# Key-threshold bit search of the MLP stage spread over 48 units, with its count and bit words moved to PSUM

A Trainium2 kernel in raw Bass, reviewed for correctness before it was run.

## The reference

~~~python
import jax, jax.numpy as jnp
from jax import lax
import numpy as np
D_MODEL = 1024
BATCH = 1
SEQ = 1024
DEPTH = 2
N_HEADS_A = 8
HEAD_DIM = 64
WIDTH_A = N_HEADS_A * HEAD_DIM
N_IDX_HEADS = 8
IDX_DIM = 32
TOPK_MAX = 256
Q_BLOCK = 128
IDX_SCALE = (N_IDX_HEADS ** -0.5) * (IDX_DIM ** -0.5)
N_GROUPS_B = 8
GROUP_DIM_B = 64
WIDTH_B = N_GROUPS_B * GROUP_DIM_B
CHUNK = 128
IN_SPLITS = (WIDTH_A, HEAD_DIM, HEAD_DIM, N_IDX_HEADS * IDX_DIM, IDX_DIM, N_IDX_HEADS, WIDTH_B, WIDTH_B)
IN_WIDTH = WIDTH_A + 2 * HEAD_DIM + N_IDX_HEADS * IDX_DIM + IDX_DIM + N_IDX_HEADS + 2 * WIDTH_B
CONV_WIDTH = 31
D_FF = 4 * D_MODEL
ROPE_THETA = 10000.0
EPS = 1e-6
N_EVEN = (DEPTH + 1) // 2
N_ODD = DEPTH // 2
kernel_name = "hybrid_dsa_gmlp_conformer_block"
def rms_norm(x, g):
    xf = x.astype(jnp.float32)
    y = xf * lax.rsqrt(jnp.mean(xf * xf, axis=-1, keepdims=True) + EPS)
    return (y * g.astype(jnp.float32)).astype(x.dtype)
def rope(x, positions):
    d = x.shape[-1]
    half = d // 2
    inv_freq = ROPE_THETA ** (-jnp.arange(half, dtype=jnp.float32) * 2.0 / d)
    ang = positions.astype(jnp.float32)[..., None] * inv_freq
    cos = jnp.cos(ang)[:, :, None, :]
    sin = jnp.sin(ang)[:, :, None, :]
    xf = x.astype(jnp.float32)
    x1, x2 = xf[..., :half], xf[..., half:]
    out = jnp.concatenate([x1 * cos - x2 * sin, x2 * cos + x1 * sin], axis=-1)
    return out.astype(x.dtype)
def split_columns(z, sizes):
    outs, start = [], 0
    for s in sizes:
        outs.append(z[..., start:start + s])
        start += s
    return outs
def dsa_attention(q, k, v, qi, ki, wi):
    B, S = q.shape[0], q.shape[1]
    topk = min(TOPK_MAX, S // 4)
    nb = S // Q_BLOCK
    key_pos = jnp.arange(S)
    ki32 = ki.astype(jnp.float32)
    def to_blocks(a):
        return a.reshape((B, nb, Q_BLOCK) + a.shape[2:]).swapaxes(0, 1)
    def block_fn(args):
        blk, qb, qib, wib = args
        t = blk * Q_BLOCK + jnp.arange(Q_BLOCK)
        causal = key_pos[None, :] <= t[:, None]
        logits = jnp.einsum('bqhe,bse->bqhs', qib.astype(jnp.float32), ki32)
        score = jnp.einsum('bqh,bqhs->bqs', wib.astype(jnp.float32), jax.nn.relu(logits))
        score = jnp.where(causal[None], score, -jnp.inf)
        _, idx = lax.top_k(score, topk)
        k_sel = jax.vmap(lambda kk, ii: kk[ii])(k, idx)
        v_sel = jax.vmap(lambda vv, ii: vv[ii])(v, idx)
        valid = idx <= t[None, :, None]
        att = jnp.einsum('bqhd,bqkd->bqhk', qb.astype(jnp.float32),
                         k_sel.astype(jnp.float32)) * (HEAD_DIM ** -0.5)
        att = jnp.where(valid[:, :, None, :], att, -jnp.inf)
        p = jax.nn.softmax(att, axis=-1)
        out = jnp.einsum('bqhk,bqkd->bqhd', p, v_sel.astype(jnp.float32))
        return out.astype(qb.dtype)
    out = lax.map(block_fn, (jnp.arange(nb), to_blocks(q), to_blocks(qi), to_blocks(wi)))
    return out.swapaxes(0, 1).reshape(B, S, -1)
def spatial_gating(uv, g_v, w_s, b_s):
    B, S = uv.shape[0], uv.shape[1]
    u, vv = uv[..., :WIDTH_B], uv[..., WIDTH_B:]
    vv = rms_norm(vv, g_v)
    vv = vv.reshape(B, S // CHUNK, CHUNK, N_GROUPS_B, GROUP_DIM_B)
    w = w_s * jnp.tril(jnp.ones((CHUNK, CHUNK), dtype=w_s.dtype))[None]
    sv = jnp.einsum('gij,bcjgd->bcigd', w, vv) + b_s.T[None, None, :, :, None]
    return u * sv.reshape(B, S, WIDTH_B)
def even_layer(x, positions, g_norm, w_in, g_q, g_k, g_kidx, g_vb, w_s, b_s, w_out):
    B, S, _ = x.shape
    h = rms_norm(x, g_norm)
    z = h @ w_in
    q, k, v, qi, ki, wi, u, vb = split_columns(z, IN_SPLITS)
    q = rope(rms_norm(q.reshape(B, S, N_HEADS_A, HEAD_DIM), g_q), positions)
    k = rope(rms_norm(k, g_k)[:, :, None, :], positions)[:, :, 0]
    qi = rope(qi.reshape(B, S, N_IDX_HEADS, IDX_DIM), positions)
    ki = rope(rms_norm(ki, g_kidx)[:, :, None, :], positions)[:, :, 0]
    wi = wi * IDX_SCALE
    a_out = dsa_attention(q, k, v, qi, ki, wi)
    b_out = spatial_gating(jax.nn.gelu(jnp.concatenate([u, vb], axis=-1)), g_vb, w_s, b_s)
    return x + jnp.concatenate([a_out, b_out], axis=-1) @ w_out
def odd_layer(x, g_norm, w_pw1, w_dw, b_dw, g_conv, w_pw2):
    h = rms_norm(x, g_norm)
    z = h @ w_pw1
    y = z[..., :D_MODEL] * jax.nn.sigmoid(z[..., D_MODEL:])
    y = lax.conv_general_dilated(
        y, w_dw[:, None, :].astype(y.dtype), window_strides=(1,),
        padding=[(CONV_WIDTH - 1, 0)], dimension_numbers=('NWC', 'WIO', 'NWC'),
        feature_group_count=D_MODEL) + b_dw
    y = jax.nn.silu(rms_norm(y, g_conv))
    return x + y @ w_pw2
def channel_mixer(x, g_norm, w1, w2):
    h = rms_norm(x, g_norm)
    return x + jnp.square(jax.nn.relu(h @ w1)) @ w2
def setup_inputs(seed: int = 0) -> dict:
    key = jax.random.key(seed)
    ks = jax.random.split(key, 24)
    f32 = jnp.float32
    nrm = lambda k, shape, scale: jax.random.normal(k, shape, f32) * scale
    gain = lambda k, shape: 1.0 + 0.05 * jax.random.normal(k, shape, f32)
    x = jax.random.normal(ks[0], (BATCH, SEQ, D_MODEL), f32)
    offs = jax.random.randint(ks[1], (BATCH, 1), 0, 1024, dtype=jnp.int32)
    positions = (offs + jnp.arange(SEQ, dtype=jnp.int32)[None, :]).astype(jnp.int32)
    return {
        "x": x,
        "positions": positions,
        "ev_g_norm": gain(ks[2], (N_EVEN, D_MODEL)),
        "ev_w_in": nrm(ks[3], (N_EVEN, D_MODEL, IN_WIDTH), D_MODEL ** -0.5),
        "ev_g_q": gain(ks[4], (N_EVEN, HEAD_DIM)),
        "ev_g_k": gain(ks[5], (N_EVEN, HEAD_DIM)),
        "ev_g_kidx": gain(ks[6], (N_EVEN, IDX_DIM)),
        "ev_g_vb": gain(ks[7], (N_EVEN, WIDTH_B)),
        "ev_w_s": nrm(ks[8], (N_EVEN, N_GROUPS_B, CHUNK, CHUNK), 0.5 * CHUNK ** -0.5),
        "ev_b_s": 1.0 + nrm(ks[9], (N_EVEN, N_GROUPS_B, CHUNK), 0.05),
        "ev_w_out": nrm(ks[10], (N_EVEN, WIDTH_A + WIDTH_B, D_MODEL), (WIDTH_A + WIDTH_B) ** -0.5),
        "od_g_norm": gain(ks[11], (N_ODD, D_MODEL)),
        "od_w_pw1": nrm(ks[12], (N_ODD, D_MODEL, 2 * D_MODEL), D_MODEL ** -0.5),
        "od_w_dw": nrm(ks[13], (N_ODD, CONV_WIDTH, D_MODEL), CONV_WIDTH ** -0.5),
        "od_b_dw": nrm(ks[14], (N_ODD, D_MODEL), 0.01),
        "od_g_conv": gain(ks[15], (N_ODD, D_MODEL)),
        "od_w_pw2": nrm(ks[16], (N_ODD, D_MODEL, D_MODEL), D_MODEL ** -0.5),
        "ff_g_norm": gain(ks[17], (DEPTH, D_MODEL)),
        "ff_w1": nrm(ks[18], (DEPTH, D_MODEL, D_FF), D_MODEL ** -0.5),
        "ff_w2": nrm(ks[19], (DEPTH, D_FF, D_MODEL), 0.5 * D_FF ** -0.5),
    }
def reference(x, positions, ev_g_norm, ev_w_in, ev_g_q, ev_g_k, ev_g_kidx, ev_g_vb,
              ev_w_s, ev_b_s, ev_w_out, od_g_norm, od_w_pw1, od_w_dw, od_b_dw,
              od_g_conv, od_w_pw2, ff_g_norm, ff_w1, ff_w2):
    for layer in range(DEPTH):
        i = layer // 2
        if layer % 2 == 0:
            x = even_layer(x, positions, ev_g_norm[i], ev_w_in[i], ev_g_q[i], ev_g_k[i],
                           ev_g_kidx[i], ev_g_vb[i], ev_w_s[i], ev_b_s[i], ev_w_out[i])
        else:
            x = odd_layer(x, od_g_norm[i], od_w_pw1[i], od_w_dw[i], od_b_dw[i],
                          od_g_conv[i], od_w_pw2[i])
        x = channel_mixer(x, ff_g_norm[layer], ff_w1[layer], ff_w2[layer])
    return x
_drawn_inputs = setup_inputs
def setup_inputs(seed=0):
    import zlib
    import numpy as np
    out = dict(_drawn_inputs(seed))
    spreads = {}
    factors = {'ev_g_q': 8.0,
     'ev_g_k': 8.0,
     'ev_g_kidx': 5.064,
     'ev_g_vb': 7.143,
     'od_b_dw': 6.855,
     'ev_b_s': 4.107,
     'od_g_norm': 3.249,
     'od_g_conv': 3.043}
    for name, (base, spread) in spreads.items():
        noise = np.random.default_rng([zlib.crc32(name.encode()), seed]).standard_normal(out[name].shape)
        drawn = base * np.exp(spread * noise) if base else spread * noise
        out[name] = __import__('jax').numpy.asarray(drawn.astype(out[name].dtype))
    for name, factor in factors.items():
        out[name] = (out[name] * factor).astype(out[name].dtype)
    return out
~~~

## The kernel before

This version passed the check below.

Parts that the change does not touch are left out, as marked.

~~~python
from contextlib import ExitStack
import numpy as np
import concourse.bass as bass
from concourse import mybir
ALU = mybir.AluOpType
ACT = mybir.ActivationFunctionType
F32 = mybir.dt.float32
F32R = mybir.dt.float32r
I32 = mybir.dt.int32
BF16 = mybir.dt.bfloat16
AX_X = mybir.AxisListType.X
P = 128
SEQ = 1024
D = 1024
KT = D // P
HALF = 512
HT = HALF // P
HEADS, HD = 8, 64
IH, ID = 8, 32
TOPK = 256
ROUNDS = TOPK // 8
GROUPS, GD = 8, 64
IDX_SCALE = (IH ** -0.5) * (ID ** -0.5)
CONV = 31
EPS = 1e-6
K0, QI0, WI0, V0 = 0, 96, 352, 360
KH = HD // 2 + ID // 2
C0 = 424
CHUNK_COLS = [C0, 512, 512, 512]
KV, QC, UC, VC = range(4)
ORDER = ((KV, QC, UC, VC), (KV, UC, VC, QC))
NSTEP = 32
NEG = -1e30
TAKEN = -3e38
G_EV, G_FF0, G_OD, G_CONV, G_FF1, B_DW = range(6)
ZB = 16
WOUT, FF0, PW1, PW2, FF1 = ZB, ZB + 8, ZB + 72, ZB + 88, ZB + 96
EARLY = (2, 3, 6, 7)
SOLO = 2
NBLOCK = ZB + 160
STAGES = [("wout", 0, WOUT, 8), ("ff0", 0, FF0, 64), ("wout", 1, WOUT, 8), ("pw1", 0, PW1, 16),
          ("ff0", 1, FF0, 64), ("pw1", 1, PW1, 16),
          ("pw2", 0, PW2, 8), ("ff1", 0, FF1, 16 * SOLO), ("pw2", 1, PW2, 8), ("ff1", 1, FF1, 16 * SOLO)]
FIRST = {}
# ... lines 45 to 48 left out
NUNIT = _n
AHEAD = 3
NORM_AT, Q_AT = (3, 2), 6
CAT_AT = ((2, 5), (1, 4))
LAST_CAT_AT = 7
def cats_at(half, a):
    t, h = a // 8, a % 8
    found = [(t - 1, g) for g in range(2) if h == CAT_AT[half][g] and t % 4]
    if h == LAST_CAT_AT and t % 4 == 3:
        found.append((t, 0))
    return found
IN_FLIGHT = (4, 2)
KEYS_TURN = {(5, 3): 0, (6, 1): 1, (6, 7): 2, (7, 6): 3, (19, 1): 4, (20, 1): 5, (21, 1): 6, (22, 1): 7}
QI_TURN = {(7, 2): 2, (8, 6): 3, (20, 7): 4, (24, 0): 5}
LOGIT_PLAN = {8: 4, 9: 4, 10: 4, 11: 4, **{at: 3 for at in range(21, 31)}, 31: 2}
LATE = 6
QI_LATE = {25: 6, 27: 7}
TOPK_PLAN = {11: 1, 12: 1, 13: 1, 14: 1, 15: 1, 18: 1, 24: 1, 25: 1}
TOPK_BESIDE = (12, 13, 14, 15, 20, 21, 22, 23)
LEFT_OUT = P // 8
assert sum(TOPK_PLAN.values()) + len(TOPK_BESIDE) == LEFT_OUT
TOPK_ALONE = (26, 26, 27, 27, 28, 29, 30)
TOPK_BEHIND = [4 * LEFT_OUT + 2 * n for n in range(len(TOPK_ALONE), ROUNDS - LEFT_OUT)]
TOPK_HEADS = [n in (12, 14, 15, 16, 17, 18, 20, 21, 22) for n in range(64)]
assert sum(TOPK_HEADS) == len(TOPK_BEHIND)
STEPS_01 = 2 * (LEFT_OUT + ROUNDS)
KEY_TILES = (4, 5, 6, 7)
BY_SIGN = (6, 7)
KEY_BITS = 31
BIG = 2.0 ** 100
SMALLEST = 2.0 ** -126
NEXT_UP = 2.0 ** -24 * (1 + 2.0 ** -10)
KEY_AT = [0] + [1 + (at % 5 == 4) for at in range(26)] + [0] * 5
KEYS_DONE_AT = {27: 0, 28: 1, 29: 2, 30: 3}
assert sum(KEY_AT) == KEY_BITS
def keys_before(unit):
    return sum(KEY_AT[:unit])
X_SQUARES = {9: (0, 1), 10: (2, 3, 4), 11: (5, 6, 7)}
SPATIAL_AT = {(14, -1): 0, (15, -1): 1, (16, -1): 2, (19, -1): 3, (26, 0): 4, (27, 2): 5, (28, 2): 6, (29, -1): 7}
Q_FIRST = (29, -1)
SLOTS_AT = {(29, 2): 0, (29, 5): 1, (30, 0): 2, (30, 3): 3, (30, 6): 4, (31, 0): 5, (31, 3): 6, (31, 6): 7}
QI_ROTATE = {4: 2, 6: 3, 19: 4, 20: 5, 27: 6, 28: 7}
Q_ROTATE = {8: 0, 11: 1, 29: 2, 31: 3}
LOGIT_TILES = [(t, h, c0, min(c0 + HALF, P * (t + 1))) for t in range(2, 8) for h in range(IH)
               for c0 in range(0, P * (t + 1), HALF)]
def chunk_of(s):
    return ORDER[s // 16][s // 4 % 4]
def processed(s):
    return {3: 4, 4: 3}.get(s, s)
def step_of(c, t):
    return 16 * (t // 4) + 4 * ORDER[t // 4].index(c) + t % 4
def turned_at(half, a):
    if a in (32, 33, 34) and half:
        return 32 if a == 32 else None
    b = a - 2 if half else a - 1 if a <= HEADS else a - 3
    first = 32 * half if half or a <= HEADS else HEADS
    return b if first <= b < 32 * half + 32 else None
def summed_at(half, a):
    if a in (34, 35) and half:
        return 32 if a == 34 else None
    b = a - 3 if half else a - 2 if a <= HEADS + 1 else a - 4
    first = 32 * half if half or a <= HEADS + 1 else HEADS
    return b if first <= b < 32 * half + 32 else None
def slots_of(half):
    return range(32 * half, 32 * half + 36 - half)
def units_behind(s):
# ... lines 115 to 147 left out
TR = transposition_groups()
CATS = [n for key, n in TR.items() if key[0] == "cat"]
LOGITS = [0, 0, 0]
for _t in range(2, 8):
    LOGITS.append(LOGITS[-1] + IH * ((_t + 4) // 4))
UPS = {("ff0", 0): 0, ("ff0", 1): 32, ("ff1", 0): 64, ("ff1", 1): 64 + 8 * SOLO}
HIDDEN = 64 + 16 * SOLO
def chunks_of(stage):
    return range(SOLO if stage == "ff1" else 4)
PAIRED = range(SOLO, 4)
TERMS = 7
A11, A12, S1, S2, S3, A22, S4 = range(TERMS)
STAGE_STEPS = 4 * TERMS
PAIRED_STAGES = 2 * len(PAIRED)
PAIRED_STEPS = PAIRED_STAGES * STAGE_STEPS
READS = {A11: ((0, 0),), A12: ((0, 1),), S1: ((1, 0), (1, 1)), S2: ((0, 0),), S3: ((0, 0), (1, 0)), A22: ((1, 1),),
         S4: ((0, 1),)}
W_SUMS = (S1, S2, S3, S4)
B_SUMS = (S1, S2, S3, A22)
STARTS = (A11, A12, S1)
COPIED = (A11, S1, S2, A22)
W_AHEAD = 6
def term_of(g):
    return g // 4 % TERMS
W_LOADS = [(m, FF1 + 16 * PAIRED[2 * m // STAGE_STEPS // 2] + 8 * (2 * m // STAGE_STEPS % 2) + 2 * m % 4 + 4 * lower, late)
           for m in range(PAIRED_STEPS // 2) for lower, late in READS[term_of(2 * m)]]
W_SLOTS = 4
# ... lines 175 to 184 left out
SQUARE_AT = {(A12, 0): 4 * S1 + 3, (A12, 1): 4 * S2 + 3, (S3, 0): 4 * A22, (S3, 1): 4 * A22 + 2,
             (A22, 0): 4 * S4, (A22, 1): 4 * S4 + 2, (S4, 0): 4 * S4 + 3, (S4, 1): 4 * TERMS + 1}
SQUARES = sorted(SQUARE_AT, key=SQUARE_AT.get)
CONV_IN = {("ff0", 1): "conv0", ("ff1", 0): "conv1"}
CONSTS = 3
CONSTS_IN = 16 * 4
CREDIT = 2
CONV_BANK = 4
ON_POOL = {2: CONV}
CONV_ORDER = ([(k, ct) for group in ((0, 1, 2), (3, 4, 5), (6, 7)) for k in range(CONV) for ct in group],
              [(k, ct) for group in ((0, 1), (3, 4), (5, 6, 7)) for k in range(CONV) for ct in group
               if k >= ON_POOL.get(ct, 0)])
BANK_OF_TILE = ((0, 1, 2, 0, 1, 2, 0, 1), (0, 1, 0, 2, 0, 1, 2, 0))
CONV_UNITS = 48
POOL_TAPS = [(k, ct) for ct in ON_POOL for k in range(1, ON_POOL[ct])]
# ... lines 200 to 215 left out
SQUARED = (range(8), (0, 1, 3, 4, 2, 5, 6, 7))
SQUARED_AT = ([1] * 8, [0, 0, 1, 1, 1, 1, 2, 2])
# ... lines 218 to 228 left out
def build(nc, x_t, positions, inv_freq, weights, gains, g_head, g_vb, w_s, b_s, w_dw, out_t):
    with ExitStack() as ctx:
        base = (nc.sbuf_base + 31) // 32 * 32
        def put(name, at, shape, dt=F32):
            size = int(np.prod(shape[1:])) * 4
            return nc.alloc_sbuf_tensor_at(name, shape, dt, offset=base + at), at + size
        KB = 1024
# ... lines 236 to 248 left out
        inv_f, at_pos = put("inv_f", a, [P, KH])
        pos_i, _ = put("pos_i", at_pos, [P, 8], I32)
        k_stack, a = put("k_stack", a, [P, 4, HD], F32R)
        ki_stack, a = put("ki_stack", a, [P, 3, ID], F32R)
# ... lines 253 to 293 left out
        gh, at_half = put("gh", a, [P, HD + 2 * KH])
        minus_half, end_half = put("minus_half", at_half, [P, HEADS])
        wdw, a = put("wdw", a, [P, KT, CONV])
        assert end_half <= a
        small, a = put("small", a, [P, 176])
        at_sums = a
        sq_ring, a = put("sq_ring", a, [P, 2, HALF])
        sq_sum, a = put("sq_sum", a, [P, HALF])
        again = a
        qi_t0, a = put("qi_t0", again, [P, IH, P], F32R)
        qi_t1, _ = put("qi_t1", at_sums, [P, IH, P], F32R)
        qi_t = [None, None, qi_t0, qi_t1, qi_t0, qi_t1, qi_t6, qi_t7]
        qi_stack, a = put("qi_stack", a, [P, IH, 3, ID], F32R)
        ws, a = put("ws", a, [P, GROUPS, P])
        rope_tables, a = put("rope_tables", a, [P, 2, 8, KH])
        sin, cos = rope_tables[:, 0], rope_tables[:, 1]
        ki_t, a = put("ki_t", a, [P, SEQ], F32R)
        late_rope, _ = put("late_rope", a, [P, HALF])
        gvb, a = put("gvb", a, [P, HALF])
        end_z = a
        a_tok0, _ = put("a_tok0", again, [P, HALF])
        rms_bc, a = put("rms_bc", again, [P, HALF])
        tri_up, _ = put("tri_up", a, [P, P])
        diag_buf, a = put("diag_buf", a, [P, HALF])
        at_t_ring = a
        t_ring, a = put("t_ring", a, [P, 2, HALF])
        mask2, _ = put("mask2", a, [P, 3 * P])
        s_ring, a = put("s_ring", a, [P, 2, HALF])
        conv_bc, a = put("conv_bc", a, [P, HALF])
        c_sum, a = put("c_sum", a, [P, HALF])
        key_tmp, _ = put("key_tmp", a - 4 * KB, [P, SEQ])
        keys, at = put("keys", a, [P, 56])
        key_bits, _ = put("key_bits", at, [P, 2, 4], I32)
        tap_early, _ = put("tap_early", a, [P, 2, HALF])
        a_tok, a = put("a_tok", a, [P, HALF])
        rms_kept, _ = put("rms_kept", a, [P, HALF])
        b_f32, _ = put("b_f32", 0, [P, 2, KT, HALF])
        pair_hid, _ = put("pair_hid", 32 * KB, [P, 2, KT, HALF])
        h_second, _ = put("h_second", 136 * KB, [P, KT, HALF])
        h_first, at = put("h_first", 136 * KB + KT * (CONV - 1 + HALF) * 4, [P, KT, HALF])
        b_kept, at = put("b_kept", at, [P, 4, HALF])
        w_more, at = put("w_more", at_t_ring, [P, 2, 2, 4, P])
        w_sum, _ = put("w_sum", at, [P, 2, 2, 4, P])
        w_kept, _ = put("w_kept", at_sums, [P, 2, 2, 4, P])
        q_t1 = nc.alloc_sbuf_tensor_at("q_t1", [P, HEADS, P], F32R, offset=base + at_t_ring)
        q_t = [q_t0, q_t1]
        assert max(a + 2 * KB, end_z) + base <= nc.sbuf_usable_end, (a, end_z)
        x_kept = nc.dram_tensor("x_kept", (P, KT, HALF), F32)
        diag = diag_buf[:]
        def yflat(k, at):
            return y_buf[:, k, bass.ds(at, HALF)]
        def scaled_tap(n):
            return (tap_early if n < sum(PW1_POOL) else u_ring)[:, n % 2]
        def gflat(g, k):
            return gain[:, g, bass.ds(k, 1)]
        psum = nc.alloc_psum_tensor("psum", [P, 8, HALF], F32)
        (key_sign, key_less, key_over, key_count, key_low, key_high, key_reach, key_gap, key_at, key_value, key_base,
         key_turned) = (keys[:, 4 * n:4 * n + 4] for n in range(12))
        key_tie = keys[:, 48:56]
        key_marks = [psum[:, 4 + 2 * z:6 + 2 * z, :].rearrange("p b n -> p (b n)")[:, 0:P * (t + 1)]
                     for z, t in enumerate(BY_SIGN)]
        key_cand, key_cut = key_bits[:, 0], key_bits[:, 1]
        pos_f = small[:, 0:8]
        r_tok = small[:, 8:16]
        st_v, st_y, st_a = small[:, 16:20], small[:, 20:24], small[:, 24:28]
        top8 = [small[:, 28:36], small[:, 36:44]]
        row_sum = [small[:, 44:52], small[:, 52:60]]
        neg_max = small[:, 60:64]
        r_inv = small[:, 64:72]
        vsum = small[:, 72:74]
        st_k = small[:, 74:78].rearrange("p (a b) -> p a b", a=2)
        r_k = pool_var[:, 4:8].rearrange("p (a b) -> p a b", a=2)
        r_v = pool_var[:, 8:10]
        w_idx = [small[:, 80 + 8 * n:88 + 8 * n] for n in range(4)]
        r_q = small[:, 112:176].rearrange("p (t h) -> p t h", t=8)
        w_tile = [raw[:, n].rearrange("p (a k) n -> p a k n", a=2) for n in range(2)] + [w_more[:, n] for n in range(2)]
        x_slot = [[x_in[:, k] for k in range(KT)],
                  [x_in[:, 4 + k] for k in range(4)] + [b_tok[:, k, :] for k in range(4, KT)]]
        def sem(name):
            return ctx.enter_context(nc.semaphore(name))
        consts_in = sem("consts_in")
        rope_in = sem("rope_in")
        far_up = sem("far_up")
        early_in = [sem("early_in0"), sem("early_in1")]
        consts_up = sem("consts_up")
        rope_up = sem("rope_up")
        rope_arg = sem("rope_arg")
        x_in_full = [sem(f"x_in_full{n}") for n in range(KT)]
        gains_in = sem("gains_in")
        ws_up = sem("ws_up")
        qi_done = sem("qi_done")
        q_done = sem("q_done")
        landed = [sem("landed0"), sem("landed1")]
        hi_up = sem("hi_up")
# ... lines 388 to 466 left out
        PREPS = ["z0", "z1", "ff0_0", "pw1_0", "ff0_1", "pw1_1", "ff1_0", "ff1_1"]
        PREP = {name: n for n, name in enumerate(PREPS)}
        STATS = ["z0", "z1", "ff0_0", "pw1_0", "ff0_1", "conv0", "pw1_1", "ff1_0", "conv1", "ff1_1"]
        STAT = {name: n for n, name in enumerate(STATS)}
        BCS = [s for s in STATS if s[0] != "z"]
        BC = {name: n for n, name in enumerate(BCS)}
        OPERAND = {("ff0", 0): (h_buf, hid_buf), ("pw1", 0): (h_buf, None), ("ff0", 1): (hid_buf, h_buf),
# ... lines 474 to 538 left out
        def b_source(v, z):
            n, term = v // TERMS, v % TERMS
            if term in (A11, A12):
                return b_block(n, int(term == A12), 0)(z)
            if term == S4:
                return b_block(n, 1, 1)(z)
            return b_kept[:, 2 * z:2 * z + 2, :] if term in (S1, S2) else b_f32[:, 1, b_tiles(v, z), :]
        def hidden_tile(g):
            term, p = term_of(g), g % 4
            return pair_hid[:, int(term in (S1, S2, S3, S4)), 4 * (term in (S1, S3, A22)) + p, :]
        @block.sync
        def _(sp):
# ... lines 551 to 651 left out
        def _(pe):
# ... lines 653 to 843 left out
            def unit(m, slot, operand, ready=None, ready_at=0, logits=()):
                pe.wait_ge(lo_up, 32 + m + 1)
                if not isinstance(m, int) or m >= 4:
                    pe.wait_ge(unit_read, m - 3)
                for k in range(KT):
# ... lines 849 to 892 left out
            def mlp(stage, half, operand, hidden):
# ... lines 894 to 896 left out
                for q in chunks_of(stage):
# ... lines 898 to 902 left out
                    down = first + 16 * q + 8
                    if q == 3 and (stage, half) == ("ff0", 0):
                        units(down, 4, hidden, hid_lo, CREDIT + ups + 8 * q, ((1, lambda: queries(4)),))
                        for r in range(4):
# ... lines 907 to 911 left out
                    if late:
                        after = conv_rms_jobs(1)
                    elif q == 3 and (stage, half) == ("ff0", 1):
                        after = conv_rms_jobs(0)
                    units(down, 8, hidden, hid_lo, CREDIT + ups + 8 * q, after)
            for name, half, _, count in STAGES:
# ... lines 918 to 922 left out
                if name == "wout":
                    pe.wait_ge(cat_lo, 8 * (half + 1))
                    for m in range(8):
# ... lines 926 to 928 left out
                        else:
                            unit(first + m, m % 4, hid_buf, logits=logits)
                elif name in ("ff0", "ff1"):
                    mlp(name, half, *OPERAND[name, half])
                elif name == "pw1":
# ... lines 934 to 959 left out
        def _(pool):
# ... lines 961 to 984 left out
            T = nc.gpsimd.tensor_tensor
# ... lines 986 to 1077 left out
            def units(first, count, job=None, last=False, taps=None, taps_from=0):
                def group(i):
                    for r in range(4):
                        if not (last and isinstance(i, int) and i == count // 4 - 1 and r >= 4 - AHEAD):
                            split_main(first + 4 * i + r + AHEAD, (r + AHEAD) % 4)
                        if job:
# ... lines 1084 to 1121 left out
            for name, half, _, count in STAGES:
                first = FIRST[name, half]
                if name in ("ff0", "ff1"):
                    mlp(name, half, OPERAND[name, half][1])
                elif name == "pw1":
# ... lines 1127 to 1156 left out
        def _(act):
# ... lines 1158 to 1166 left out
            def square(n0, k, ring, src):
                n = n0 + k
                if not isinstance(n, int) or n >= 2:
                    wait_apart(act, prep_sum, n - 1, passed_s)
                nc.scalar.activation(ring, src, ACT.Square).then_inc(prep_sq, 1)
# ... lines 1172 to 1192 left out
            def evacuate(s):
# ... lines 1194 to 1199 left out
                if c == KV:
# ... lines 1201 to 1204 left out
                    if s:
                        act.wait_ge(z_read, s)
                    keys = src[:, K0:QI0].rearrange("p (a d) -> p a d", a=2)
                    for n, (at, d) in enumerate(((0, HD // 2), (HD // 2, ID // 2))):
                        nc.scalar.activation(junk[:, n * HD:n * HD + 2 * d].rearrange("p (a d) -> p a d", a=2),
                                             keys[:, :, at:at + d], ACT.Square, scale=r,
                                             accum_out=st_k[:, t % 2, n:n + 1])
                    nc.scalar.activation(v_tok[:, t, :], src[:, V0:V0 + HD], ACT.Copy, scale=r)
# ... lines 1213 to 1259 left out
            def split_main(m, slot, landings):
                if not isinstance(m, int) or m >= 4:
                    act.wait_ge(unit_up, m - 3)
                if isinstance(m, int) and m < 4:
                    act.wait_ge(z_up, NSTEP)
                act.wait_ge(landed[slot % 2], 16 * landings)
# ... lines 1266 to 1366 left out
            def units(first, count, job=None, last=False, unrolled=False, taps=None, taps_from=0):
                def group(i):
                    for r in range(4):
                        if not (last and isinstance(i, int) and i == count // 4 - 1 and r >= 4 - AHEAD):
                            split_main(first + 4 * i + r + AHEAD, (r + AHEAD) % 4,
                                       15 + first // 2 + 2 * i + (r + AHEAD) // 2)
# ... lines 1373 to 1432 left out
            def key_unit(unit):
                if unit == 0:
                    act.wait_ge(key_signs_up, 1)
                    for t in BY_SIGN:
                        nc.scalar.activation(score[t][:], score[t][:], ACT.Copy,
                                             scale=key_sign[:, t - 4:t - 3]).then_inc(key_signed, 1)
                for n in range(keys_before(unit), keys_before(unit + 1)):
                    act.wait_ge(key_next, n + 1)
                    if n == 0:
                        act.wait_ge(key_signed, len(BY_SIGN))
                    for z, t in enumerate(BY_SIGN):
                        nc.scalar.activation(key_marks[z], score[t][:],
                                             ACT.Sign, bias=key_cand[:, t - 4:t - 3].bitcast(F32), scale=-1.0,
                                             accum_out=key_count[:, t - 4:t - 3]).then_inc(key_counted, 1)
            def mlp(stage, half, hidden, following):
                first, ups = FIRST[stage, half], UPS[stage, half]
                for q in chunks_of(stage):
                    def hidden_hi(i, r):
                        k = 4 * i + r
                        n = ups + 8 * q + k
                        act.wait_ge(unit_read, first + 16 * q + k + 1)
                        act.wait_ge(hid_lo, CREDIT + n - 1)
                        nc.scalar.activation(s_ring[:, r % 2], t_ring[:, r % 2], ACT.Square).then_inc(squared, 1)
                        wait_apart(act, squared, CREDIT + n + 1, passed_s)
                        nc.scalar.activation(flat(hidden, 0, k), s_ring[:, r % 2], ACT.Copy).then_inc(hid_hi, 1)
                    squares = None
                    if q == SOLO - 1 and (stage, half) == ("ff1", 0):
                        act.wait_ge(act_lo, CREDIT + 8)
                        squares = conv_squares(1)
                    if q == 0 and (stage, half) == ("ff1", 0):
                        done = sum(PW1_POOL + PW2_POOL)
                        units(first, 8, hidden_hi, taps=FF1_POOL[:8], taps_from=done)
                        units(first + 8, 8, taps=FF1_POOL[8:], taps_from=done + sum(FF1_POOL[:8]))
                        continue
                    if q == 3 and (stage, half) == ("ff0", 1):
                        squares = conv_squares(0)
                    if (stage, half) == ("ff0", 0) and q < 2:
                        units(first + 16 * q, 8, both(hidden_hi, lambda i, r: key_unit(16 * q + 4 * i + r)), unrolled=True)
                        units(first + 16 * q + 8, 8, lambda i, r: key_unit(16 * q + 8 + 4 * i + r), unrolled=True)
                        continue
                    late = q == SOLO - 1 and (stage, half) == ("ff1", 0)
                    units(first + 16 * q, 8, both(hidden_hi, squares), unrolled=late)
                    job = None
                    if q == chunks_of(stage)[-1]:
                        if (stage, half) == ("ff0", 0):
                            queries(4)
                        down = first + 16 * q + 8
                        job = both(final(down, half, *following) if following else None,
                                   swish(1, hid_buf) if (stage, half) == ("ff1", 0) else None)
                    units(first + 16 * q + 8, 8, job, last=(q == SOLO - 1 and (stage, half) == ("ff1", 1)))
            def keep_second(i, r):
                k = 4 * i + r
                nc.scalar.activation(h_second[:, k, :], flat(xt[1], None, k), ACT.Copy, scale=gflat(G_FF1, k)
                                     ).then_inc(h_second_up, 1)
            for name, half, _, count in STAGES:
                first = FIRST[name, half]
                if (name, half) == ("wout", 0):
                    attention(0)
                if (name, half) == ("wout", 1):
                    attention(1)
                if name == "wout" and half == 0:
                    prepare = final(first, half, "ff0_0", G_FF0, h_buf)
                    for m in range(9):
                        if m < 8:
                            split_main(m + AHEAD, (m + AHEAD) % 4, 15 + (m + AHEAD) // 2)
                            relu(late_logits(m)[0])
                        if m:
                            prepare((m - 1) // 4, (m - 1) % 4)
                        if m < 8:
# ... lines 1502 to 1528 left out
                else:
                    if (name, half) == ("ff0", 1):
                        act.wait_ge(y_up, CREDIT + 9)
                    if (name, half) == ("ff1", 0):
                        act.wait_ge(y_up, CREDIT + 18)
                    mlp(name, half, OPERAND[name, half][1],
                        {("ff0", 1): ("pw1_1", G_OD, hid_buf)}.get((name, half)))
            def split_weights(m):
                if m < 4:
# ... lines 1538 to 1566 left out
            def square_hidden(n, term, z):
                g = n * STAGE_STEPS + 4 * term + 2 * z
                at = 4 * (term in (S3, A22)) + 2 * z
                x = pair_hid[:, int(term in (S3, S4)), at:at + 2, :]
                if term == A22:
                    act.wait_ge(product_copied, reads_through(g + 1, True))
# ... lines 1573 to 1596 left out
        def _(dve):
            V = nc.vector
# ... lines 1599 to 1603 left out
            def rsqrt(dst, v, n):
                y, a = st_y[:, 0:n], st_a[:, 0:n]
                link(V.tensor_scalar(y.bitcast(I32), v.bitcast(I32), 1, None, ALU.logical_shift_right))
                link(V.tensor_scalar(y.bitcast(I32), y.bitcast(I32), -1.0, float(0x5F3759DF), ALU.mult, ALU.add))
                for step in range(3):
                    link(V.tensor_tensor(a, y, y, ALU.mult))
# ... lines 1610 to 1633 left out
            def add_squares(n, ring):
                dve.wait_ge(prep_sq, n + 1)
                if not isinstance(n, int) or n >= 1:
                    dve.wait_ge(prep_sum, n)
                V.tensor_tensor(sq_sum[:], sq_sum[:], sq_ring[:, ring], ALU.add).then_inc(prep_sum, 1)
# ... lines 1639 to 1675 left out
            TWO_PI = 2 * np.pi
# ... lines 1677 to 1679 left out
            MAGIC = 1.5 * 2 ** 23
# ... lines 1681 to 1762 left out
            def topk_maxima(z, tiles, done):
                if not isinstance(done, int) or done:
                    wait_apart(dve, topk_step, done - (len(tiles) - 1) + z, passed_v)
                V.max(top8[z], score[tiles[z]][:]).then_inc(topk_step, 1)
# ... lines 1767 to 1777 left out
            def start_keys():
                for z, t in enumerate(KEY_TILES):
                    link(V.tensor_scalar(key_tmp[:, 0:P * (t + 1)], score[t][:], 0.0, 0.0, ALU.is_ge, ALU.add,
                                         accum_out=key_count[:, z:z + 1]))
                link(V.tensor_scalar(key_sign, key_count, TOPK - 0.5, 2.0, ALU.is_gt, ALU.mult))
                V.tensor_scalar(key_sign, key_sign, 1.0, None, ALU.subtract).then_inc(key_signs_up, 1)
                dve.wait_ge(key_signs_up, 1)
                for z, t in enumerate(KEY_TILES):
                    n = P * (t + 1)
                    V.tensor_scalar(key_less[:, z:z + 1], key_sign[:, z:z + 1], (n + 1) / 2 - TOPK, -(n + 1) / 2,
                                    ALU.mult, ALU.add)
                    V.tensor_scalar(key_over[:, z:z + 1], key_sign[:, z:z + 1], float(n + 1 - 2 * TOPK), -1.0,
                                    ALU.mult, ALU.add)
                    V.tensor_scalar(key_base[:, z:z + 1], key_sign[:, z:z + 1], n / 2, TOPK - n / 2, ALU.mult, ALU.add)
                V.tensor_scalar(key_turned, key_sign, -0.5, 0.5, ALU.mult, ALU.add)
                for z, t in enumerate(KEY_TILES):
                    if t not in BY_SIGN:
                        V.tensor_scalar(score[t][:], score[t][:], key_sign[:, z:z + 1], None, ALU.mult)
                link(V.memset(key_cand.bitcast(F32), 2.0))
                dve.sem_inc(key_next, 1)
            def next_cand(n, zs):
                bit, after = 1 << (KEY_BITS - 1 - n), (1 << (KEY_BITS - 1 - n)) >> 1
                if zs.start:
                    dve.wait_ge(key_counted, len(BY_SIGN) * (n + 1))
                    link(V.tensor_tensor(key_gap[:, zs], key_count[:, zs], key_over[:, zs], ALU.subtract))
                    link(V.tensor_scalar(key_cut[:, zs], key_gap[:, zs], 0.0, float(bit), ALU.is_gt, ALU.mult))
                else:
                    link(V.tensor_scalar(key_cut[:, zs], key_count[:, zs], 0.0, float(bit), ALU.is_lt, ALU.mult))
                link(V.scalar_tensor_tensor(out=key_cand[:, zs], in0=key_cut[:, zs], scalar=after, in1=key_cand[:, zs],
                                            op0=ALU.bitwise_xor, op1=ALU.bitwise_xor))
                if zs.start:
                    dve.sem_inc(key_next, 1)
            def count_keys(z, bound, counts):
                t = KEY_TILES[z]
                marks = key_tmp[:].bitcast(BF16)[:, SEQ * (z % 2):SEQ * (z % 2) + P * (t + 1)]
                return V.tensor_scalar(marks, score[t][:], bound, key_less[:, z:z + 1], ALU.is_ge,
                                       ALU.add, accum_out=counts[:, z:z + 1])
            def key_bit(n):
                if n:
                    next_cand(n - 1, slice(2, 4))
                for z in range(2):
                    ins = count_keys(z, key_cand[:, z:z + 1].bitcast(F32), key_count)
                link(ins)
                next_cand(n, slice(0, 2))
            def key_values():
                next_cand(KEY_BITS - 1, slice(2, 4))
                cand = key_cand.bitcast(F32)
                link(V.scalar_tensor_tensor(out=key_low, in0=cand, scalar=SMALLEST, in1=cand, op0=ALU.is_ge, op1=ALU.mult))
                link(V.scalar_tensor_tensor(out=key_high, in0=key_low, scalar=NEXT_UP, in1=key_low, op0=ALU.mult, op1=ALU.add))
                for z in range(len(KEY_TILES)):
                    ins = count_keys(z, key_high[:, z:z + 1], key_count)
                    if z % 2:
                        link(ins)
                link(V.tensor_tensor(key_gap, key_high, key_low, ALU.subtract))
                link(V.tensor_scalar(key_reach, key_count, 0.0, None, ALU.is_ge))
                link(V.tensor_tensor(key_at, key_reach, key_gap, ALU.mult))
                link(V.tensor_tensor(key_at, key_at, key_low, ALU.add))
                V.tensor_tensor(key_value, key_at, key_sign, ALU.mult)
                link(V.tensor_tensor(key_count, key_count, key_less, ALU.subtract))
            def select_keys(z):
                t = KEY_TILES[z]
# ... lines 1839 to 1841 left out
                if t in BY_SIGN:
                    dve.wait_ge(key_counted, len(BY_SIGN) * KEY_BITS)
                link(V.tensor_scalar(ties, s, key_at[:, one], BIG, ALU.is_equal, ALU.mult))
                V.tensor_scalar(s, s, key_sign[:, one], key_value[:, one], ALU.mult, ALU.is_le)
                link(V.tensor_tensor_scan(ranks, ties, ties, 0.0, ALU.add, ALU.max))
                link(V.tensor_scalar(tie[0], ranks[:, n - 1:n], 1 / BIG, None, ALU.mult))
                V.scalar_tensor_tensor(out=tie[1], in0=tie[0], scalar=key_reach[:, one], in1=key_count[:, one],
                                       op0=ALU.mult, op1=ALU.subtract)
                link(V.tensor_scalar(tie[2], tie[0], key_turned[:, one], key_base[:, one], ALU.mult, ALU.add))
                link(V.scalar_tensor_tensor(out=tie[3], in0=tie[1], scalar=key_sign[:, one], in1=tie[2], op0=ALU.mult,
                                            op1=ALU.add))
                link(V.tensor_scalar(tie[3], tie[3], BIG, None, ALU.mult))
# ... lines 1854 to 1857 left out
            def key_unit(unit):
                if unit == 0:
                    start_keys()
                for n in range(keys_before(unit), keys_before(unit + 1)):
                    key_bit(n)
                if unit in KEYS_DONE_AT:
                    if KEYS_DONE_AT[unit] == 0:
                        key_values()
                    select_keys(KEYS_DONE_AT[unit])
            def split_queries(t):
                dve.wait_ge(q_done, t + 1)
# ... lines 1869 to 2076 left out
            def normalise_inputs():
                dve.wait_ge(h_second_up, KT)
                for k in range(KT):
                    V.tensor_tensor(h_second[:, k, :], h_second[:, k, :], rms_bc[:], ALU.mult).then_inc(h_second_up, 1)
                dve.wait_ge(h_first_in, 16)
                for k in range(KT):
                    V.scalar_tensor_tensor(out=h_first[:, k, :], in0=h_first[:, k, :], scalar=gflat(G_FF1, k),
                                           in1=rms_kept[:], op0=ALU.mult, op1=ALU.mult).then_inc(h_first_up, 1)
            def mlp(stage, half, following):
                first, ups = FIRST[stage, half], UPS[stage, half]
                name = name_of(stage, half)
                conv = CONV_IN.get((stage, half))
                conv_half = int(half == 0)
                rms_diag(name)
                rms_spread(name, rms_bc)
                if (stage, half) == ("ff1", 0):
                    link(V.tensor_copy(rms_kept[:], rms_bc[:]))
                if (stage, half) == ("ff0", 1):
                    dve.wait_ge(y_up, CREDIT + 9)
                if conv:
                    dve.wait_ge(consts_in, CONSTS_IN + 16)
                    dve.wait_ge(y_up, CREDIT + 9 * (conv_half + 1))
                for q in chunks_of(stage):
                    up, down = first + 16 * q, first + 16 * q + 8
                    def relu_scaled(i, r):
                        k = 4 * i + r
                        n = ups + 8 * q + k
                        dve.wait_ge(unit_up, up + k + 1)
                        dve.wait_ge(squared, CREDIT + n - 1)
                        V.scalar_tensor_tensor(out=t_ring[:, r % 2], in0=psum[:, r, :], scalar=0.0, in1=rms_bc[:],
                                               op0=ALU.max, op1=ALU.mult).then_inc(unit_read, 1)
                    late = (stage, half) == ("ff1", 0)
                    if (stage, half) == ("ff0", 0) and q < 2:
                        for r in range(16):
                            if r < 8:
                                relu_scaled(r // 4, r % 4)
                            else:
                                add_residual(down, half)((r - 8) // 4, r % 4)
                            key_unit(16 * q + r)
                        continue
                    if late and q == 0:
                        for r in range(16):
                            if r < 8:
                                relu_scaled(r // 4, r % 4)
                            else:
                                add_residual(down, half)((r - 8) // 4, r % 4)
                            done = FF1_FROM + sum(FF1_TAPS[:r])
                            convolve(1, done, done + FF1_TAPS[r])
                        continue
                    if conv and not late and q < 3:
                        for r in range(16):
                            done = 16 * q + r
                            if r < 8:
                                relu_scaled(r // 4, r % 4)
                            else:
                                add_residual(down, half)((r - 8) // 4, r % 4)
                            convolve(0, CONV * KT * done // CONV_UNITS, CONV * KT * (done + 1) // CONV_UNITS)
                        continue
                    if late:
                        link(V.memset(c_sum[:], 0.0))
                    if late:
                        squares = conv_squares(1)
                        for r in range(8):
                            relu_scaled(r // 4, r % 4)
                            done = FF1_FROM + sum(FF1_TAPS[:16 + r])
# ... lines 2142 to 2150 left out
                    if q == chunks_of(stage)[-1]:
# ... lines 2152 to 2154 left out
                        if following:
                            clear_sum()
                        if (stage, half) == ("ff0", 0):
                            split_queries(4)
                            residual = add_residual(down, half)
# ... lines 2160 to 2181 left out
            for name, half, _, count in STAGES:
# ... lines 2183 to 2244 left out
                else:
                    mlp(name, half, {("ff0", 1): ("pw1_1", G_OD, hid_buf)}.get((name, half)))
            def sum_activations(v, z):
                n, term = v // TERMS, v % TERMS
# ... lines 2249 to 2296 left out
def kernel(**inputs):
# ... lines 2298 to 2338 left out
    args = [nc.dram_tensor(name, a.shape, mybir.dt.from_np(a.dtype), kind="ExternalInput").ap()
            for name, a in arrays.items()]
    out_t = nc.dram_tensor("out_t", (KT, P, SEQ), F32, kind="ExternalOutput").ap()
# ... lines 2342 to 2345 left out
~~~

## The change

The bitwise search for the top-k threshold of query tiles 4 to 7 runs beside the first MLP of half 0. The change stretches its 31 bits over 48 units, at most one bit per unit, instead of packing them into 32, so that VectorE and ScalarE carry a more even load. The per-bit counts `key_count` and the bit word `key_cut` move from SBUF to the last eight columns of PSUM bank 7. The two ScalarE mark areas swap bank pairs, so that the shorter one (tile 6, 896 columns) leaves those columns free.

~~~diff
--- before.py
+++ after.py
@@ -77,10 +77,11 @@
 KEY_BITS = 31
 BIG = 2.0 ** 100
 SMALLEST = 2.0 ** -126
 NEXT_UP = 2.0 ** -24 * (1 + 2.0 ** -10)
-KEY_AT = [0] + [1 + (at % 5 == 4) for at in range(26)] + [0] * 5
-KEYS_DONE_AT = {27: 0, 28: 1, 29: 2, 30: 3}
+KEY_UNITS = 48
+KEY_AT = [0] + [int(at % 4 > 0) for at in range(42)] + [0] * 5
+KEYS_DONE_AT = {43: 0, 44: 1, 45: 2, 46: 3}
 assert sum(KEY_AT) == KEY_BITS
 def keys_before(unit):
     return sum(KEY_AT[:unit])
 X_SQUARES = {9: (0, 1), 10: (2, 3, 4), 11: (5, 6, 7)}
@@ -322,9 +323,9 @@
         conv_bc, a = put("conv_bc", a, [P, HALF])
         c_sum, a = put("c_sum", a, [P, HALF])
         key_tmp, _ = put("key_tmp", a - 4 * KB, [P, SEQ])
         keys, at = put("keys", a, [P, 56])
-        key_bits, _ = put("key_bits", at, [P, 2, 4], I32)
+        key_bits, _ = put("key_bits", at, [P, 4], I32)
         tap_early, _ = put("tap_early", a, [P, 2, HALF])
         a_tok, a = put("a_tok", a, [P, HALF])
         rms_kept, _ = put("rms_kept", a, [P, HALF])
         b_f32, _ = put("b_f32", 0, [P, 2, KT, HALF])
@@ -346,14 +347,15 @@
             return (tap_early if n < sum(PW1_POOL) else u_ring)[:, n % 2]
         def gflat(g, k):
             return gain[:, g, bass.ds(k, 1)]
         psum = nc.alloc_psum_tensor("psum", [P, 8, HALF], F32)
-        (key_sign, key_less, key_over, key_count, key_low, key_high, key_reach, key_gap, key_at, key_value, key_base,
-         key_turned) = (keys[:, 4 * n:4 * n + 4] for n in range(12))
+        (key_sign, key_less, key_over, key_low, key_high, key_reach, key_gap, key_at, key_value, key_base,
+         key_turned) = (keys[:, 4 * n:4 * n + 4] for n in range(11))
+        key_count, key_cut = psum[:, 7, HALF - 8:HALF - 4], psum[:, 7, HALF - 4:HALF].bitcast(I32)
         key_tie = keys[:, 48:56]
-        key_marks = [psum[:, 4 + 2 * z:6 + 2 * z, :].rearrange("p b n -> p (b n)")[:, 0:P * (t + 1)]
+        key_marks = [psum[:, 6 - 2 * z:8 - 2 * z, :].rearrange("p b n -> p (b n)")[:, 0:P * (t + 1)]
                      for z, t in enumerate(BY_SIGN)]
-        key_cand, key_cut = key_bits[:, 0], key_bits[:, 1]
+        key_cand = key_bits[:]
         pos_f = small[:, 0:8]
         r_tok = small[:, 8:16]
         st_v, st_y, st_a = small[:, 16:20], small[:, 20:24], small[:, 24:28]
         top8 = [small[:, 28:36], small[:, 36:44]]
@@ -1465,9 +1467,9 @@
                         units(first + 8, 8, taps=FF1_POOL[8:], taps_from=done + sum(FF1_POOL[:8]))
                         continue
                     if q == 3 and (stage, half) == ("ff0", 1):
                         squares = conv_squares(0)
-                    if (stage, half) == ("ff0", 0) and q < 2:
+                    if (stage, half) == ("ff0", 0) and 16 * q < KEY_UNITS:
                         units(first + 16 * q, 8, both(hidden_hi, lambda i, r: key_unit(16 * q + 4 * i + r)), unrolled=True)
                         units(first + 16 * q + 8, 8, lambda i, r: key_unit(16 * q + 8 + 4 * i + r), unrolled=True)
                         continue
                     late = q == SOLO - 1 and (stage, half) == ("ff1", 0)
@@ -2105,9 +2107,9 @@
                         dve.wait_ge(squared, CREDIT + n - 1)
                         V.scalar_tensor_tensor(out=t_ring[:, r % 2], in0=psum[:, r, :], scalar=0.0, in1=rms_bc[:],
                                                op0=ALU.max, op1=ALU.mult).then_inc(unit_read, 1)
                     late = (stage, half) == ("ff1", 0)
-                    if (stage, half) == ("ff0", 0) and q < 2:
+                    if (stage, half) == ("ff0", 0) and 16 * q < KEY_UNITS:
                         for r in range(16):
                             if r < 8:
                                 relu_scaled(r // 4, r % 4)
                             else:
~~~

## The check

The check is the build for the chip, then a run in the instruction-level simulator with its race detector on. The run must end, and the outputs must be finite and agree with the reference within bounds. The ways it can end:

A. it passes
B. a data race: two accesses to the same memory (SBUF, PSUM or DRAM) that nothing orders, a PSUM bank conflict among them
C. a semaphore race: a wait that different increments can meet, or an increment or clear that is not ordered with a wait and can change what the wait sees
D. deadlock or hang: instructions wait on each other for ever, whether the build finds the cycle, the simulator stops, or the run times out
E. NaN or inf turns up in an output or on the way
F. wrong values: finite, but they differ from the reference by more than the check allows
G. a read of memory that was never written or still holds another tile's data, or an access out of bounds
H. the build refuses the kernel: no space, an operand or instruction that the hardware rules do not allow, or a check of the builder such as low-precision accumulation
I. the chip stops the program with an error

## The review, before the run

**Schedule.** `KEY_AT` has 1 + 42 + 5 = 48 entries. Of `range(42)`, 11 values are multiples of 4, which leaves 31 ones, and the assert holds. The last bit (n = 30) falls in unit 42. `key_values` runs in unit 43 and the selections in 43 to 46. `16 * q < KEY_UNITS` takes q = 0, 1, 2 on both engines, so ScalarE and VectorE visit units 0 to 47 alike. Safe.

**Semaphores.**
- For bit n, ScalarE waits `key_next >= n + 1`. VectorE gives one increment in `start_keys` and one in each `next_cand(n - 1, slice(2, 4))`.
- VectorE waits `key_counted >= 2 * (n + 1)`, and ScalarE gives two per bit. The final need is 62, met in unit 42 and waited for in unit 43.
- A VectorE wait for bit n-1 always refers to an earlier unit, and `hidden_hi` precedes `key_unit` on ScalarE as before. No cycle appears.

**SBUF.** `keys` now uses 44 columns, with `key_tie` still at 48:56, and `key_bits` only shrinks. `key_tmp` lies over `conv_bc` and `c_sum`, whose visible uses are in the conv of later stages. `a_tok` lies over `keys` and belongs to half 1's attention, after this MLP. Safe as far as shown.

**PSUM bytes.** `key_marks[0]` is banks 6-7, columns 0:896, so it ends at column 384 of bank 7. `key_marks[1]` fills banks 4-5. `key_count` is 504:508 and `key_cut` is 508:512 of bank 7, so no bytes overlap. The scratch lines of `select_keys` are not shown; a `ranks` or `ties` area fixed at banks 6-7 would overwrite the counts for tile 7.

**Operand rules.** Each visible VectorE instruction takes at most one PSUM tensor: `key_count` with `key_over`, `key_cut` with `key_cand`, `tie[0]` with `key_count`. All PSUM writes are 4-byte. Every count is written in `start_keys` before it is read. The integer and float arithmetic is unchanged.

**PE against banks 4-7.** `queries(4)` comes in q = 3, after PE has waited for `unit_read` values that VectorE posts after unit 46. `start_keys` reads the finished scores, so it should follow ScalarE's reads of the logits. Safe.

**ScalarE against VectorE in bank 7.** This place deserves the least trust. In `key_bit(n)`, the call `next_cand(n - 1, slice(2, 4))` ends with `dve.sem_inc(key_next, 1)`. That releases ScalarE for bit n. ScalarE then writes `key_marks[0]`, whose last 384 columns are in bank 7. Both its activations also write `accum_out=key_count[:, t - 4:t - 3]` in bank 7.

Meanwhile VectorE goes straight on. `count_keys` for z = 0 and 1 writes `key_count[:, 0:2]`. `next_cand(n, slice(0, 2))` then reads those counts and writes and reads `key_cut[:, 0:2]`, all in bank 7. The next wait on `key_counted` comes only in the following `key_bit` or in `key_values`. Nothing orders the two engines inside a bit, and this holds for all 31 bits.

The durations make the overlap close to certain: ScalarE streams 896 and 1024 elements while VectorE streams 640 and 768. Before the change these words were in SBUF, so banks 4-7 had only ScalarE in this phase.

The Trainium skill's page "PSUM — Partial Sum Buffer" says that ScalarE and VectorE accesses to one bank and quadrant collide even at disjoint columns, reads and writes alike. Ordering must therefore be by bank, and all four quadrants are touched here. Separate columns do not close this suspicion; only a detector that compares bytes alone would let it through.

Chances: A 0.34, B 0.53, C 0.01, D 0.02, E 0.01, F 0.03, G 0.01, H 0.04, I 0.01.

Forecast: B.

## The result

The version failed with a data race.

~~~text
PsumBankConflict: PSUM bank conflict (core 0): Activation WRITE(psum) and the earlier DVE READ(psum) both use PSUM bank 7, partitions 0-31, and nothing orders them: the earlier instruction is DVE instruction #504 and engine Activation is only synchronized with DVE instructions through #500. Two engines may not access one 2048-byte PSUM bank within the same 32-partition quadrant at the same time, reads included and whether or not their bytes overlap (here partitions 0-127 on DVE and 0-127 on Activation): the bank is one single-ported RAM per partition and the hardware does not arbitrate. On trn2 the NEFF runs to completion and NRT reports TRAINIUM_NC_ERROR_TYPE_PSUM_COLLISION (NRT_EXEC_COMPLETED_WITH_ERR, code 1004), a colliding read can return corrupted data and a colliding Activation or DVE write is mostly dropped; measured for every pairing of a PE write, an Activation read or write and a DVE read or write in one block, clean across quadrants and across banks. Order the two with a semaphore wait, or put them on different banks. (neuron-cc's scheduler fences such pairs, in a pass concourse does not run; Tile serializes the accesses to each PSUM bank.)
Prior Instruction I-19941 : DVE TensorScalarPtr wait:S[dve_chain]>=91 out=[dt.int32@key_bits_128_set:[[4, 128], [1, 2]]] in=[dt.int32@psum_set+4092:[[4096, 128], [1, 2]], 536870912, dt.int32@key_bits_128_set:[[4, 128], [1, 2]]] op0=AluOpType.bitwise_xor reverse0=False op1=AluOpType.bitwise_xor reverse1=False apply_transpose=False is_tensor_scalar_addr=False is_scalar_tensor_tensor=True is_tensor_tensor_scan=False negate_second_output=False  update:S[dve_chain]++1
Current Instruction I-15429 : ACT Activation wait:S[key_signed]>=2 out=[dt.float32@psum_set+3072:[[4096, 128], [1, 896]], dt.float32@psum_set+4090:[[4096, 128], [1, 1]]] in=[dt.float32@score6_87_set:[[896, 128], [1, 896]], dt.float32@key_bits_128_set+2:[[4, 128], [1, 1]], -1, 0] func=ActivationFunctionType.Sign  update:S[key_counted]++1
~~~

## The repair

A later version passed the same check. Against the failing version:

~~~diff
--- before.py
+++ after.py
@@ -346,20 +346,20 @@
         def scaled_tap(n):
             return (tap_early if n < sum(PW1_POOL) else u_ring)[:, n % 2]
         def gflat(g, k):
             return gain[:, g, bass.ds(k, 1)]
         psum = nc.alloc_psum_tensor("psum", [P, 8, HALF], F32)
         (key_sign, key_less, key_over, key_low, key_high, key_reach, key_gap, key_at, key_value, key_base,
          key_turned) = (keys[:, 4 * n:4 * n + 4] for n in range(11))
         key_count, key_cut = psum[:, 7, HALF - 8:HALF - 4], psum[:, 7, HALF - 4:HALF].bitcast(I32)
         key_tie = keys[:, 48:56]
-        key_marks = [psum[:, 6 - 2 * z:8 - 2 * z, :].rearrange("p b n -> p (b n)")[:, 0:P * (t + 1)]
-                     for z, t in enumerate(BY_SIGN)]
+        key_marks = [psum[:, 4:6, :].rearrange("p b n -> p (b n)")[:, 0:P * (t + 1)] for t in BY_SIGN]
+        key_signs = psum[:, 6, 0:4]
         key_cand = key_bits[:]
         pos_f = small[:, 0:8]
         r_tok = small[:, 8:16]
         st_v, st_y, st_a = small[:, 16:20], small[:, 20:24], small[:, 24:28]
         top8 = [small[:, 28:36], small[:, 36:44]]
         row_sum = [small[:, 44:52], small[:, 52:60]]
         neg_max = small[:, 60:64]
         r_inv = small[:, 64:72]
         vsum = small[:, 72:74]
@@ -1437,21 +1437,23 @@
                     act.wait_ge(key_signs_up, 1)
                     for t in BY_SIGN:
                         nc.scalar.activation(score[t][:], score[t][:], ACT.Copy,
                                              scale=key_sign[:, t - 4:t - 3]).then_inc(key_signed, 1)
                 for n in range(keys_before(unit), keys_before(unit + 1)):
                     act.wait_ge(key_next, n + 1)
                     if n == 0:
                         act.wait_ge(key_signed, len(BY_SIGN))
                     for z, t in enumerate(BY_SIGN):
+                        if z:
+                            act.wait_ge(key_counted, len(BY_SIGN) * n + z)
                         nc.scalar.activation(key_marks[z], score[t][:],
                                              ACT.Sign, bias=key_cand[:, t - 4:t - 3].bitcast(F32), scale=-1.0,
-                                             accum_out=key_count[:, t - 4:t - 3]).then_inc(key_counted, 1)
+                                             accum_out=key_signs[:, t - 4:t - 3]).then_inc(key_counted, 1)
             def mlp(stage, half, hidden, following):
                 first, ups = FIRST[stage, half], UPS[stage, half]
                 for q in chunks_of(stage):
                     def hidden_hi(i, r):
                         k = 4 * i + r
                         n = ups + 8 * q + k
                         act.wait_ge(unit_read, first + 16 * q + k + 1)
                         act.wait_ge(hid_lo, CREDIT + n - 1)
                         nc.scalar.activation(s_ring[:, r % 2], t_ring[:, r % 2], ACT.Square).then_inc(squared, 1)
@@ -1795,19 +1797,19 @@
                 for z, t in enumerate(KEY_TILES):
                     if t not in BY_SIGN:
                         V.tensor_scalar(score[t][:], score[t][:], key_sign[:, z:z + 1], None, ALU.mult)
                 link(V.memset(key_cand.bitcast(F32), 2.0))
                 dve.sem_inc(key_next, 1)
             def next_cand(n, zs):
                 bit, after = 1 << (KEY_BITS - 1 - n), (1 << (KEY_BITS - 1 - n)) >> 1
                 if zs.start:
                     dve.wait_ge(key_counted, len(BY_SIGN) * (n + 1))
-                    link(V.tensor_tensor(key_gap[:, zs], key_count[:, zs], key_over[:, zs], ALU.subtract))
+                    link(V.tensor_tensor(key_gap[:, zs], key_signs[:, zs], key_over[:, zs], ALU.subtract))
                     link(V.tensor_scalar(key_cut[:, zs], key_gap[:, zs], 0.0, float(bit), ALU.is_gt, ALU.mult))
                 else:
                     link(V.tensor_scalar(key_cut[:, zs], key_count[:, zs], 0.0, float(bit), ALU.is_lt, ALU.mult))
                 link(V.scalar_tensor_tensor(out=key_cand[:, zs], in0=key_cut[:, zs], scalar=after, in1=key_cand[:, zs],
                                             op0=ALU.bitwise_xor, op1=ALU.bitwise_xor))
                 if zs.start:
                     dve.sem_inc(key_next, 1)
             def count_keys(z, bound, counts):
                 t = KEY_TILES[z]
~~~

## Which parts matter

Each of these was run through the same check:

- only the part of the repair at lines 355 to 356 (from `key_marks = [psum[:, 6 - 2 * z:8 - 2 * z, :].rearrange("p b n -> p (b `) of the failing version: failed with a data race, as before
- the repair without its part at lines 1446 to 1448 (from `nc.scalar.activation(key_marks[z], score[t][:],`) of the failing version: failed with a data race, as before
- the repair without its part at lines 1804 to 1804 (from `link(V.tensor_tensor(key_gap[:, zs], key_count[:, zs], key_over[:, zs]`) of the failing version: produced NaN or inf ("NonfiniteError: key_bits_128 has 21 nonfinite elements, 16.40625%")

## Why

**The lines.** The change puts VectorE's working words in PSUM:

`key_count, key_cut = psum[:, 7, HALF - 8:HALF - 4], psum[:, 7, HALF - 4:HALF].bitcast(I32)`

ScalarE works in the same bank in two ways. `key_marks[0]` covers banks 6-7 up to column 384 of bank 7, and both Sign activations write `accum_out=key_count[:, t - 4:t - 3]`. The columns are disjoint, but the bank is shared on all partitions.

**Matching the message.** The DVE instruction carries the scalar 536870912, which is 2^29. In `next_cand`, `after` is `(1 << (KEY_BITS - 1 - n)) >> 1`, so n = 0. Its input `psum_set+4092` is 7 * 512 + 508, which is `key_cut[:, 0:2]`. It is therefore the last instruction of `next_cand(0, slice(0, 2))`.

The Activation writes 896 elements at 3072 (bank 6, column 0) and one at 4090 (bank 7, column 506, `key_count[:, 2:3]`). It waits for `key_signed` >= 2, which occurs only under `if n == 0`. It is tile 6's activation for bit 0.

**Order of events.** `start_keys` ends with the memset of `key_cand` and `dve.sem_inc(key_next, 1)`. That meets ScalarE's `act.wait_ge(key_next, n + 1)` for bit 0. `KEY_AT` is 0 for units 0 and 1, so bit 0 falls in unit 2, and VectorE first runs `relu_scaled` of units 1 and 2. Those wait on `squared`, which ScalarE raises before its bit 0, and not on the Sign activations. Then come two `count_keys`, the `key_cut` and the `key_cand` instruction of `next_cand(0, slice(0, 2))`. These are the four instructions after the `relu_scaled` of unit 2, which ScalarE's `hidden_hi` of that unit waits for through `unit_read`. This fits "#504" against "through #500", if that `relu_scaled` is #500. VectorE's next wait on `key_counted` is in the following bit, so later bits have the same gap.

**The repair.** Three pieces separate the banks.
- - `key_marks` puts both mark areas in banks 4-5, and `key_signs = psum[:, 6, 0:4]` is added.
- `accum_out=key_signs[:, t - 4:t - 3]` takes ScalarE's counts out of bank 7.
- `next_cand` reads `key_signs[:, zs]` for columns 2:4.

Bank 7 is then VectorE's alone in this search. Bank 6 is still shared, but in turns. VectorE reads it after `dve.wait_ge(key_counted, len(BY_SIGN) * (n + 1))` and before it raises `key_next`, and ScalarE writes it again only after that. This is a cure, not a silenced check.

The added `act.wait_ge(key_counted, len(BY_SIGN) * n + z)` serves the new layout, in which both activations write the same mark bytes. It was not run apart from the `accum_out` change.

**Runs of parts.**
- The layout alone still races. By the code, the accumulators still go to bank 7.
- Without the ScalarE part it still races, and the accumulators go to bank 7 there too. In both runs the two activations also write the same mark bytes without the added wait. The messages of these two runs are not printed, so which race was reported is not shown.
- Without the `next_cand` line the run gives NaN or inf. VectorE then reads `key_count[:, 2:4]`, left over from `start_keys`. The decision is the same at every bit, so a row that always keeps its bit reaches an exponent of all ones. This explanation is read from the code.

The 48-unit schedule (`KEY_UNITS`, `KEY_AT`, `KEYS_DONE_AT`) stays in the passing version, so it is not the cause. Moving `key_count` and `key_cut` back to SBUF under that schedule was not run.

## On a chip

It would do harm on a chip whenever the accesses overlap in time, and the code orders nothing to prevent that. The Trainium skill's page "PSUM — Partial Sum Buffer" reports a hardware error (status 1004) for every ScalarE and VectorE pairing measured on one bank and quadrant, disjoint columns included. It also reports wrong data for colliding reads and mostly dropped colliding writes, which here could corrupt the counts and bit decisions.

## The review in hindsight

The forecast was right, and so was the place named. The deciding step was to follow VectorE past the increment of `key_next` to its next wait on `key_counted`, and to list what it touches in bank 7 in between. The tool's pair, a read of `key_cut[:, 0:2]` against the Sign activation of the same bit, is in that list.

One detail is loose. The review says the call `next_cand(n - 1, slice(2, 4))` "releases ScalarE for bit n", but the reported pair belongs to bit 0, where the increment at the end of `start_keys` meets the `key_next` wait. The review had counted that increment earlier, and the gap is the same: nothing orders VectorE's four instructions for that bit against ScalarE's Sign activations.

The 0.34 left for a pass rested on "only a detector that compares bytes alone would let it through". The message states that the check goes by bank and quadrant.

## What to carry to other kernels

When small working words move from SBUF into spare columns of a PSUM bank, list every engine that touches any column of that bank, accumulator outputs included. Spare columns do not separate two engines: order them by semaphore for each bank and quadrant, or use different banks. After each increment that releases another engine, follow the releasing engine to its next wait that proves the released work complete, past waits that do not, and check every bank it touches on the way. When a result moves to a new bank, move its writer and its reader together: moving only the writer left the reader on stale counts and gave nonfinite values here.
